# A change to a kernel

A Trainium2 kernel in Tile. Each change is traced through the code before it is run; then its result is given, and at the end why.

## The inputs

From the reference program:

~~~python
D_MODEL = 1024
BATCH = 1
SEQ = 1024
DEPTH = 1
HEAD_DIM = 64
GRID_W = 64
NA_HEADS = 8
NA_KH_MAX = 8
NA_KW = 16
NA_QCB = NA_KW
NA_SPAN = 2 * NA_KW
SW_HEADS = 8
SW_KV_HEADS = 2
SW_WINDOW = 128
SW_BLOCK = 128
T5_BUCKETS = 32
T5_MAX_DIST = 128
FFN_HIDDEN = -(-8 * D_MODEL // (3 * 256)) * 256
A_W = NA_HEADS * HEAD_DIM
B_QW = SW_HEADS * HEAD_DIM
B_KVW = SW_KV_HEADS * HEAD_DIM
IN_WIDTHS = [A_W, A_W, A_W, B_QW, B_KVW, B_KVW, D_MODEL, D_MODEL]
IN_WIDTH = sum(IN_WIDTHS)
IN_SPLITS = list(np.cumsum(IN_WIDTHS)[:-1])
RMS_EPS = 1e-6
NEG_INF = -1e30
kernel_name = "hybrid_natten_swa_gated_encoder_block"
_drawn_inputs = setup_inputs
def setup_inputs(seed: int = 0) -> dict:
    key = jax.random.key(seed)
    ks = jax.random.split(key, 18)
    f32 = jnp.float32
    def w(k, shape, fan_in):
        return jax.random.normal(k, shape, f32) * fan_in ** -0.5
    def gain(k, shape):
        return 1.0 + 0.05 * jax.random.normal(k, shape, f32)
    return {
        "x": jax.random.normal(ks[0], (BATCH, SEQ, D_MODEL), f32),
        "norm_mix": gain(ks[1], (DEPTH, D_MODEL)),
        "w_in": w(ks[2], (DEPTH, D_MODEL, IN_WIDTH), D_MODEL),
        "q_norm_a": gain(ks[3], (DEPTH, HEAD_DIM)),
        "k_norm_a": gain(ks[4], (DEPTH, HEAD_DIM)),
        "rpb_a": 0.1 * jax.random.normal(ks[5], (DEPTH, 2 * NA_KH_MAX - 1, 2 * NA_KW - 1, NA_HEADS), f32),
        "q_norm_b": gain(ks[6], (DEPTH, HEAD_DIM)),
        "k_norm_b": gain(ks[7], (DEPTH, HEAD_DIM)),
        "sink_b": 1.0 + 0.5 * jax.random.normal(ks[8], (DEPTH, SW_HEADS), f32),
        "t5_table": 0.1 * jax.random.normal(ks[9], (T5_BUCKETS, SW_HEADS), f32),
        "w_branch_a": w(ks[10], (DEPTH, A_W, D_MODEL), A_W),
        "w_branch_b": w(ks[11], (DEPTH, B_QW, D_MODEL), B_QW),
        "w_out": w(ks[12], (DEPTH, D_MODEL, D_MODEL), D_MODEL),
        "norm_ffn": gain(ks[13], (DEPTH, D_MODEL)),
        "w_gate": w(ks[14], (DEPTH, D_MODEL, FFN_HIDDEN), D_MODEL),
        "w_up": w(ks[15], (DEPTH, D_MODEL, FFN_HIDDEN), D_MODEL),
        "w_down": w(ks[16], (DEPTH, FFN_HIDDEN, D_MODEL), FFN_HIDDEN),
    }
def setup_inputs(seed=0):
    import zlib
    import numpy as np
    out = dict(_drawn_inputs(seed))
    spreads = {}
    factors = {'norm_mix': 5.489,
     'q_norm_a': 8.0,
     'k_norm_a': 8.0,
     'rpb_a': 6.878,
     'q_norm_b': 8.0,
     'k_norm_b': 8.0,
     'sink_b': 8.0,
     't5_table': 8.0,
     'norm_ffn': 6.508}
    for name, (base, spread) in spreads.items():
        noise = np.random.default_rng([zlib.crc32(name.encode()), seed]).standard_normal(out[name].shape)
        drawn = base * np.exp(spread * noise) if base else spread * noise
        out[name] = __import__('jax').numpy.asarray(drawn.astype(out[name].dtype))
    for name, factor in factors.items():
        out[name] = (out[name] * factor).astype(out[name].dtype)
    return out
~~~

## The kernel

This version passes the check below. Parts that the changes do not touch are left out, as marked.

~~~python
from contextlib import ExitStack
import numpy as np
import concourse.bass as bass
import concourse.tile as tile
from concourse import mybir
from concourse.masks import make_identity
from concourse._compat import with_exitstack
F32 = mybir.dt.float32
# ... lines 9 to 14 stand in the diff
T = 1024
D = 1024
FFN = 2816
# ... lines 18 to 23 stand in the diff
        return ((128 * idx, 128), (512 + 128 * idx, 128), (1024 + 128 * idx, 128)), 2, 2
    return ((1536 + 256 * idx, 256), (2048 + 64 * idx, 64), (2176 + 64 * idx, 64)), 4, 1
@with_exitstack
def block_kernel(ctx, tc, x, xt, xo, small, w_qkv, w_gates, rpb, t5, w_branch, w_out, w_gate, w_up, w_down,
                 onehot, namask, out):
    nc = tc.nc
    P = 128
    cst = ctx.enter_context(tc.tile_pool(name="cst", bufs=1))
    big = ctx.enter_context(tc.tile_pool(name="big", bufs=1))
    wp = ctx.enter_context(tc.tile_pool(name="wp", bufs=1))
    hx = ctx.enter_context(tc.tile_pool(name="hx", bufs=1))
    psp = ctx.enter_context(tc.tile_pool(name="psp", bufs=1, space=bass.MemoryType.PSUM))
    drp = ctx.enter_context(tc.tile_pool(name="drp", bufs=1, space=bass.MemoryType.DRAM))
# ... lines 37 to 39 left out
    def bank(tag, name):
        return psp.tile([P, 512], F32, tag=tag, name=name, bufs=BANKS[tag])
    def f(ap):
        return ap.bitcast(F32)
    def split(hi, lo, src, eng=None, scale=None):
        if scale is None:
            a = nc.scalar.copy(hi, src)
            b = (eng or nc.vector).tensor_tensor(lo, src, f(hi), ALU.subtract)
        else:
            a = nc.scalar.activation(hi, src, AF.Copy, scale=scale)
            b = nc.vector.scalar_tensor_tensor(lo, src, scale, f(hi), op0=ALU.mult, op1=ALU.subtract)
        return a.ins, b.ins
    NWU = 8
    def w_hi(name):
        return wp.tile([P, 512], F32R, tag="whi", name=name + "h", bufs=NWU)
    def w_lo(name):
        return wp.tile([P, 512], F32R, tag="wlo", name=name + "l", bufs=NWU)
    def w_stage(name):
        return wp.tile([P, 1024], F32, tag="wst", name=name + "s", bufs=2)
    def slot_u(nm, dt=F32):
        return big.tile([P, T], dt, tag="U", name=nm, bufs=8)
    def slot_v(nm, dt=F32):
        return big.tile([P, T], dt, tag="V", name=nm, bufs=8)
    def operand(tag, nm):
        z = big.tile([P, 2, 512], F32R, tag=tag, name=nm, bufs=16 if tag == "H" else 8)
        return z[:, 0, :], z[:, 1, :]
    sum_rows = {}
    def load_pair(j, room, put):
        sum_rows[j] = [room(f"x{z}{j}") for z in "eo"]
        for a, z in enumerate(sum_rows[j]):
            put(z, xt[tok(2 * j + a), :])
    def half_cols(h):
        return slice(h * 512, h * 512 + 512)
    LO, HI = half_cols(0), half_cols(1)
# ... lines 74 to 77 left out
    def temp2(nm):
        return hx.tile([P, 1024], F32, tag="T", name=nm, bufs=2)
    def tok(t):
        return slice(t * P, (t + 1) * P)
    ident = cst.tile([P, P], F32, name="ident")
    make_identity(nc, ident)
    mhalf = cst.tile([P, 16], F32, name="mhalf")
    nc.gpsimd.memset(mhalf, -0.5)
    cols = cst.tile([P, 28], F32, name="cols")
    gmix = cols[:, 0:8]
# ... lines 88 to 90 left out
    gffn = cols[:, 20:28]
    h = [[None, None] for k in range(8)]
    for e, c in ((0, 1), (0, 0), (1, 0), (1, 1)):
        for k in range(e, 8, 2):
            h[k][c] = operand("H", f"h{k}_{c}")
    xts = [[(slot_v if c else slot_u)(f"x{c}_{j}").rearrange("p (k t) -> p k t", k=2) for j in range(4)]
# ... lines 97 to 102 stand in the diff
        if kk is None:
            nc.sync.dma_start(xts[c][j], xo[row:row + P, :].rearrange("p (k t) -> p k t", k=2))
        else:
            row += kk * HD
            nc.sync.dma_start(xts[c][j][:, kk, :], xo[row:row + HD, :].rearrange("r (a t) -> (r a) t", a=2))
    def feature(k, c):
        split(*h[k][c], xts[c][k // 2][:, k % 2, :], scale=gmix[:, k:k + 1])
    rows = {}
    def load_rows(t):
        rows[t] = slot_u(f"rows{t}")
        nc.sync.dma_start(rows[t], x[tok(t), :])
    def row_squares(*which):
        for t in which:
            nc.scalar.activation(rows[t], rows[t], AF.Square, accum_out=rows_rs[:, t:t + 1])
    def row_norm(c):
        d = slice(4 * c, 4 * c + 4)
# ... lines 119 to 124 stand in the diff
    def wide_norm(c, ps):
        spread(ps, rows_rs[:, 4 * c:4 * c + 4])
        nc.scalar.copy(wide_rs[c], ps)
    def load_small():
        nc.scalar.dma_start(cols, small)
# ... lines 130 to 135 stand in the diff
    load_x(0, 0, 0)
    o_dram = drp.tile([16 * P, T], F32, name="o_dram")
    swe = drp.tile([8, 512], F32, name="swe")
    nae = drp.tile([64, 744], F32, name="nae")
    g_dram = drp.tile([32 * P, 512], F32, name="g_dram")
    y_dram = drp.tile([9 * P, 512], F32, name="y_dram")
# ... lines 142 to 144 left out
    vnat = drp.tile([2 * T, HD], F32, name="vnat")
    class GroupWeights:
        def __init__(self, gi, spare=()):
            self.gi, self.spare = gi, spare
            self.st, self.his, self.los = [], [], []
        def load(self, u):
            run(self.loads(u))
        def loads(self, u):
            st = (self.spare[u - 2] if self.spare and u > 1 else w_stage(f"wg{self.gi}_{u}"))[:, :768]
            self.st.append(st.rearrange("p (k c) -> p k c", k=2))
            row = (4 * self.gi + u) * P
            for k in ((0, 1), (1, 2)) if self.gi == 0 and u < 2 else ((0, 2),):
                c = slice(384 * k[0], 384 * k[1])
                nc.sync.dma_start(st[:, c], w_qkv[row:row + P, c])
                yield
        def split(self, k):
            hi, lo = w_hi(f"wg{self.gi}_{k}"), w_lo(f"wg{self.gi}_{k}")
            src = self.st[k // 2][:, k % 2, :]
            if self.gi == 0 and k < 2:
                nc.vector.tensor_copy(hi[:, :384], src)
                nc.vector.tensor_tensor(lo[:, :384], src, f(hi[:, :384]), ALU.subtract)
            else:
                split(hi[:, :384], lo[:, :384], src, nc.gpsimd if k % 2 and self.gi > 1 else nc.vector)
            self.his.append(hi)
# ... lines 169 to 175 left out
    groups = {}
# ... lines 177 to 183 left out
                pending.pop(0)()
    def projection(gi, weights, pending, after=None):
        kind, idx = order[gi]
        ap = att["pool"]
        b = "a" if kind == "na" else "b"
        _, nq, nk = group_columns(kind, idx)
# ... lines 190 to 200 stand in the diff
            if gi:
                for part in parts:
                    att["split"] = part()().ins
            else:
                for low in [part() for part in parts]:
                    low()
        def layout(s0):
            sw = kind == "sw"
            def rev_put(z, own, oth, src, g):
                if sw:
                    def to(z, rows):
                        return z[rows, :].rearrange("p (b r h x) -> p b r h x", b=8, r=2, h=2)[:, :, :, 1 - s0 // 4, :]
                    src = src.rearrange("p (b r x) -> p b r x", b=8, r=2)[:, :, ::-1, ::-1]
                else:
                    def to(z, rows):
                        return z[rows, s0 * P:(s0 + 4) * P].rearrange("p (b x) -> p b x", b=4)
                    src = src.rearrange("p (b x) -> p b x", b=4)[:, :, ::-1]
                hi_of, lo_of = to(z, own), to(z, oth)
                nc.scalar.activation(hi_of, src, AF.Copy, scale=g)
                return lambda: nc.vector.scalar_tensor_tensor(lo_of, src, g, f(hi_of), op0=ALU.mult, op1=ALU.subtract)
            def spot(tp, rows, j):
                return tp[rows, :].rearrange("p (r s c) -> p s r c", s=4, r=16)[:, j] if sw else tp[rows, tok(j)]
            def rows16(z):
                return z.rearrange("p (r x) -> p r x", r=16) if sw else z
            def put(z, rows):
                if not sw:
                    return z[rows, s0 * P:(s0 + 4) * P]
                return z[rows, :].rearrange("p (r h x) -> p r h x", r=16, h=2)[:, :, s0 // 4, :]
            def put_both(z, own, oth, src, g):
                nc.scalar.activation(put(z, own), rows16(src), AF.Copy, scale=g)
                return lambda: nc.vector.scalar_tensor_tensor(put(z, oth), rows16(src), g, f(put(z, own)),
                                                              op0=ALU.mult, op1=ALU.subtract)
            def pair(p_):
                tq = bank("pj" if gi or not s0 else "t", f"tq{gi}_{s0}_{p_}")
                for j in range(4):
                    nc.tensor.transpose(spot(tq, slice(0, P), j), qns[s0 + j][:, tok(p_)], ident)
                both([lambda e=e, own=own, oth=oth: rev_put(q[2 * p_ + e], own, oth, tq[own, :], gq[b][own, :])
                      for e, (own, oth) in enumerate(SIDES)])
            def keys():
                tk = bank("pj" if gi else "o", f"tk{gi}_{s0}")
                for j in range(4):
                    nc.tensor.transpose(spot(tk, slice(0, nk * HD), j), qns[s0 + j][:, nq * HD:nqk], ident)
                both([lambda e=e, own=own, oth=oth: put_both(k1[e], own, oth, tk[own, :], gk[b][own, :])
                      for e, (own, oth) in enumerate(SIDES[:nk])])
                for e, (own, oth) in enumerate(SIDES[:nk]):
                    for c in ([slice(0, T)] if s0 and kind == "sw" else
                              [slice(s0 * P, s0 * P + 512)] if kind == "na" else []):
                        nc.sync.dma_start(f(k2[e][oth, c]), f(k1[e][own, c]))
                        nc.sync.dma_start(f(k2[e][own, c]), f(k1[e][oth, c]))
            def done():
# ... lines 251 to 259 stand in the diff
            lh, ll = (z[:, tok(t % 4)] for z in h[k][t // 4])
            for n in which:
                nc.tensor.matmul(ps[:, :384], (lh, lh, ll)[n], (his, los, his)[n][k][:, :384],
                                 start=(k == 0 and n == 0), stop=(k == 7 and n == 2))
        def squares(tiles):
            n, t0 = len(tiles), tiles[0][0]
            behind = ExitStack()
            if n == 1 and t0 == 4 and kind == "na":
                behind.enter_context(tc.issue_after(att["split"]))
            ss = ap.tile([P, 16], F32, tag="ss", name=f"ss{gi}_{t0}", bufs=4)[:, :n * nh]
            norms = ss.rearrange("p (t h) -> p t h", h=nh)
            for i, (t, ps) in enumerate(tiles):
                qn = ap.tile([P, 320], F32, tag="qn", name=f"qn{gi}_{t}", bufs=7)
                nc.scalar.activation(qn[:, :nqk], ps[:, :nqk], AF.Square)
                nc.vector.tensor_reduce(norms[:, i], qn[:, :nqk].rearrange("p (h e) -> p h e", e=HD),
                                        axis=AX.X, op=ALU.add)
                qns.append(qn)
            if n == 1:
                nc.gpsimd.tensor_scalar(ss, ss, 1.0, rows_eps[:, t0:t0 + 1], op0=ALU.mult, op1=ALU.add)
            else:
                nc.gpsimd.tensor_tensor(norms, norms, rows_eps[:, t0:t0 + n].unsqueeze(2).to_broadcast([P, n, nh]),
                                        ALU.add)
# ... lines 282 to 316 stand in the diff
                nc.vector.tensor_mul(qns[t][:, :nqk].rearrange("p (h e) -> p h e", e=HD),
                                     ps[:, :nqk].rearrange("p (h e) -> p h e", e=HD),
                                     norms[:, i].unsqueeze(2).to_broadcast([P, nh, HD]))
            pending.extend(layout(t - 3) if t % 4 == 3 else [])
        def finish(tiles):
            state = squares(tiles)
            values_out(tiles)
            scalings(*state)
        if gi == 0:
            done = []
            for c in range(2):
                banks = [bank(*z) for z in ((("pj", "pj0_0"), ("pj", "pj0_1"), ("pj", "pj0_2"), ("o", "pj0_3")),
                                            (("s", "pj0_4"), ("s", "pj0_5"), ("t", "pj0_6"), ("t", "pj0_7")))[c]]
                for k in range(8):
                    if not c and k < 4:
                        for part in range(3):
                            for j in range(4):
                                multiply(banks[j], j, k, (part,))
                        for j in range(4):
                            yield 0.489
                        continue
                    for j in range(4):
                        multiply(banks[j], 4 * c + j, k)
                        if c and k in (5, 6) and j == 1:
                            pop(pending)
                        yield 0.489
# ... lines 343 to 349 stand in the diff
                        row_squares(4, 5)
                done += banks
            for k in range(6, 8):
                after.split(k)
            row_squares(6, 7)
            row_norm(1)
            state = squares([(t, done[t]) for t in range(4, 8)])
            values_out(state[0])
            att["scalings"] = lambda: scalings(*state)
            return
# ... lines 360 to 367 stand in the diff
                        scalings(*held)
                        held = ()
                if after and t == 6 and k in (3, 7):
                    after.load(k // 4)
                if after and t == 7 and k:
                    after.split(k - 1)
# ... lines 374 to 376 left out
            if gi == 1 and t < 2:
                held = squares([(t, ps)])
                values_out(held[0])
                if t == 0:
                    att["scalings"]()
                    scalings(*held)
            else:
                finish([(t, ps)])
            if after and t == 7:
                after.split(7)
    def load_units(nm, src, n):
        st = w_stage(nm)
# ... lines 389 to 391 left out
        for u in range(n // 4):
            hi, lo = w_hi(f"{nm}_{u}"), w_lo(f"{nm}_{u}")
# ... lines 394 to 396 left out
    def product(ps, blocks, moving):
        n = len(blocks)
        for k, ((wh, wl), (mh, ml)) in enumerate(zip(blocks, moving)):
            nc.tensor.matmul(ps, wh, mh, start=(k == 0), stop=False)
            nc.tensor.matmul(ps, wh, ml, start=False, stop=False)
            nc.tensor.matmul(ps, wl, mh, start=False, stop=(k == n - 1))
            yield 0.648
    def run(gen):
        for _ in gen:
            pass
    def gate_weights(br, d):
        return load_units(f"wg{br}{d}", w_gates[tok(8 * br + d), :], 8)
    def gate_rows(d, br, half):
        row = (4 * d + 2 * br + half) * P
        return g_dram[row:row + P, :]
    def plain_gate(d, br, wg, step=None, room=()):
        for half in range(2):
            pg = bank("pj", f"pg{d}_{br}_{half}")
            for k, cost in enumerate(product(pg, wg, [h[k][half] for k in range(8)])):
# ... lines 416 to 418 left out
            raw = room[half] if room else wp.tile([P, 512], F32, tag=("whi", "wlo")[half],
                                                  name=f"graw{d}_{br}_{half}", bufs=NWU)
            nc.vector.tensor_mul(raw, pg, wide_rs[half])
            nc.sync.dma_start(gate_rows(d, br, half), raw)
# ... lines 423 to 427 left out
    def filler(pending):
        for gi in range(1, len(order)):
            for i, cost in enumerate(projection(gi, weights[gi], pending, weights.get(gi + 1))):
# ... lines 431 to 434 left out
        for i, (d, br) in enumerate(todo[:3]):
            def step(half, k):
                if i == 0 and not half and k in (1, 4):
                    wide_norm(k // 4, bank("pj", f"wide{k}"))
                if (i, half, k) == (1, 0, 0):
                    load_pair(0, slot_v, dma)
                at_step = 16 * i + 8 * half + k
                if at_step == 32:
                    load_pair(1, slot_v, dma)
                if at_step in range(29, 37) or at_step in range(40, 48):
                    if at_step in (29, 40):
                        j = at_step // 40
                        g22 = early.setdefault("g22", slot_u("g22h") if not j else None)
# ... lines 448 to 459 left out
            yield from plain_gate(d, br, wg, step)
# ... lines 461 to 464 left out
    def row_sums(j, g22):
        (b11, b12), (b21, b22) = (halves(z) for z in sum_rows[j])
        ga, gb = (gmix[:, 2 * j + a:2 * j + a + 1] for a in range(2))
        t1, t2 = halves(temp2(f"ta{j}"))
        t3, t4 = halves(temp2(f"tb{j}"))
        def put(p, t, scale=None):
            mv[p][j] = operand("U" if p in (5, 6) else "V", f"hs{p}_{j}")
            split(*mv[p][j], t, scale=scale)
        nc.vector.tensor_tensor(t1, b12, b11, ALU.subtract)
# ... lines 474 to 476 left out
        nc.scalar.activation(g22, b22, AF.Copy, scale=gb)
        nc.vector.scalar_tensor_tensor(t2, t1, ga, g22, op0=ALU.mult, op1=ALU.subtract)
# ... lines 479 to 481 left out
        nc.vector.scalar_tensor_tensor(t3, b12, ga, g22, op0=ALU.mult, op1=ALU.subtract)
# ... lines 483 to 485 left out
        nc.vector.scalar_tensor_tensor(t4, b21, gb, t2, op0=ALU.mult, op1=ALU.add)
# ... lines 487 to 491 left out
    spare = {0: [slot_u("wst2"), slot_u("wst3")], 1: [slot_v("wst4"), slot_v("wst5")]}
    weights = {gi: GroupWeights(gi, spare.get(gi, ())) for gi in range(len(order))}
    idle = bank("o", "idle")
    def warm_up(n):
        for i in range(n):
            nc.tensor.transpose(idle[:, tok(i % 4)], ident, ident)
    warm_up(15)
    with tc.tile_pool(name="at", bufs=1) as ap:
        att["pool"] = ap
        def window_table():
            oh = ap.tile([P, 512], F32, tag="bias", name="oh", bufs=2)[:40, :]
            ohr = ap.tile([P, 512], F32R, tag="bias", name="ohr", bufs=2)[:40, :]
# ... lines 504 to 506 left out
            nc.vector.tensor_copy(t5s[32:40, :], ident[32:40, 32:40])
# ... lines 508 to 523 left out
                nc.sync.dma_start(nae[8 * h:8 * h + 8, :].rearrange("p (a b) -> p a b", b=24),
                                  bass.AP(src.tensor, src.offset, [[1, 8], [31, 31], [1, 24]]))
        def load_bias(hd):
            kind, h = hd["kind"], hd["h"]
            bt = hd["table"] = ap.tile([P, 768], F32, tag="bias", name=f"b{kind}{h}", bufs=2)
            if kind == "sw":
# ... lines 530 to 536 stand in the diff
        def bias_table(hd):
            bt = hd["table"]
            if hd["kind"] == "sw":
                return lambda qb: bt[:, 128:384] if qb == 0 else (bt[:, 0:256] if qb == 7 else bt[:, 0:384])
            v = hd["raw"].rearrange("p (a d b) -> p d a b", a=16, d=3)
            for o in (0, 384):
                ins = (nc.gpsimd if hd is not heads[0] else nc.vector).tensor_tensor(
                    bt[:, o:o + 384].rearrange("p (d a b) -> p d a b", d=3, a=16), v,
                    bt[:, o:o + 384].rearrange("p (d a b) -> p d a b", d=3, a=16), ALU.add)
                if hd is not heads[0]:
                    tc.keep_in_program_order(ins)
            return lambda qb: bt[:, 512:768] if qb == 0 else (bt[:, 384:640] if qb == 7 else bt[:, 0:384])
        heads = []
        for gi, (kind, idx) in enumerate(order):
            nq, nk = (2, 2) if kind == "na" else (4, 1)
            heads += [dict(gi=gi, kind=kind, hl=hl, kl=hl * nk // nq, h=idx * nq + hl, nq=nq, O={}, E={}, P={})
# ... lines 553 to 559 stand in the diff
            s = bank("s", "s" + nm_)
            qs = q[hd["hl"]][:, tok(qb)]
            ks = slice(b0 * P, b0 * P + n)
            nc.tensor.matmul(s[:, :n], qs, k1[hd["kl"]][:, ks], start=True, stop=False)
            nc.tensor.matmul(s[:, :n], qs, k2[hd["kl"]][:, ks], start=False, stop=True)
            E = ap.tile([P, 386], F32, tag="E", name="E" + nm_, bufs=3)
            nm = ap.tile([P, 2], F32, tag="nm", name="nm" + nm_, bufs=4)
            sw = hd["kind"] == "sw"
            sk = nsink[:, hd["h"]:hd["h"] + 1]
            att["bound"] = nc.vector.tensor_tensor_reduce(E[:, :n], s[:, :n], hd["bias"](qb), -1.0, sk if sw else 1e30,
                                           ALU.add, ALU.min, nm[:, 0:1]).ins
            m = n
            if sw:
                nc.gpsimd.tensor_copy(E[:, n:n + 1], sk)
                m = n + 1
            att["high"] = nc.scalar.activation(E[:, :m], E[:, :m], AF.Exp, bias=nm[:, 0:1], scale=-1.0,
# ... lines 576 to 585 stand in the diff
            nc.sync.dma_start(turned.rearrange("p (r c) -> p r c", c=P), parts.rearrange("p r a c -> p (r a c)"), transpose=True)
        def store_half(hd, half):
            if not half:
# ... lines 589 to 604 stand in the diff
                a, z = max(q0, half * 4), min(q1, half * 4 + 3)
                first = half not in hd["O"]
# ... lines 607 to 621 stand in the diff
        fill_it = filler(pending)
        done_chunks = [0.0, 0]
        def fill(target):
            done_chunks[0] = max(done_chunks[0], target)
            while done_chunks[1] < done_chunks[0]:
                if next(fill_it, None) is None:
                    done_chunks[1] = 1 << 30
                done_chunks[1] += 1
        steps = [(hd, qb) for hd in heads for qb in range(8)]
        n = len(steps)
        blocks = [(hd, kb) for hd in heads for kb in range(8)]
# ... lines 633 to 673 left out
        for i, _ in enumerate(projection(0, weights[0], pending, weights[1])):
# ... lines 675 to 679 left out
        for gi, (kind, _) in enumerate(order):
            due.append(64 * gi + (26 if gi == 0 else 18 if kind == "sw" else 12))
# ... lines 682 to 685 left out
        for g in range(n + LP):
            before = plan[g - 1] if g else due[0]
            if g < n:
                hd, qb = steps[g]
                while hd["gi"] not in ready:
# ... lines 691 to 693 left out
                scores(hd, qb)
# ... lines 695 to 708 left out
    hp = ctx.enter_context(tc.tile_pool(name="hp", bufs=1, reuse_waits="tile"))
    def scratch(nm):
        return hp.tile([P, 512], F32, tag="S", name=nm, bufs=2)
    def weight_sum(nm):
        return hp.tile([P, 512], F32, tag="ws", name=nm, bufs=6)
    def scratch2(nm):
        return hp.tile([P, 1024], F32, tag="e4", name=nm, bufs=4)
    def w_stage2(nm):
        return hp.tile([P, 1024], F32, tag="wf", name=nm, bufs=2)
# ... lines 718 to 720 left out
    def in_turn(*gens):
        gens = list(gens)
        while gens:
            gens = [g for g in gens if next(g, gens) is not gens]
    def bank_sets():
        return [{b: bank(t, f"bank{b}{i}") for b, t in zip("XYVZ", tags)}
                for i, tags in enumerate((("s", "pj", "s", "pj"), ("t", "pj", "t", "o")))]
    chain = [att["high"], att["low"]]
    def in_chain(hi, lo, src, sums=lambda: None):
        with ExitStack() as line:
            for ins in chain:
                line.enter_context(tc.issue_after(ins))
            sums()
            chain[:] = split(hi, lo, src)
    class Seven:
        turn = 0
        def __init__(self, nm, a, n, mv, sets, early=False):
            self.nm, self.n, self.mv, self.early = nm, n, mv, early
# ... lines 739 to 741 left out
            s = [None] + [weight_sum(f"s{i}{nm}")[:, :n * P].rearrange("p (j c) -> p j c", c=P) for i in range(1, 5)]
            self.sums = {1: (s[1], a21, a22, ALU.add), 2: (s[2], a11, s[1], ALU.subtract),
                         3: (s[3], a21, a11, ALU.subtract), 4: (s[4], a12, s[2], ALU.add)}
            self.src = {1: a11, 2: a12, 3: s[4], 4: a22, 5: s[1], 6: s[2], 7: s[3]}
            self.parts = {}
        def add_up(self, *which):
            for i in which:
                if i in self.sums:
                    nc.vector.tensor_tensor(*self.sums.pop(i))
        def prepare(self, p):
            if p not in self.parts:
                hi, lo = self.parts[p] = w_hi(f"{self.nm}_{p}"), w_lo(f"{self.nm}_{p}")
                in_chain(*(z[:, :self.n * P].rearrange("p (j c) -> p j c", c=P) for z in (hi, lo)), self.src[p],
                         lambda: self.add_up(*{5: (1,), 6: (1, 2), 7: (3,), 3: (1, 2, 4)}.get(p, ())))
            return self.parts[p]
        def step(self, p, rows=None):
            hi, lo = self.prepare(p)
            z = {1: "X", 2: "X", 5: "V", 6: "Z" if self.early else "Y", 3: "Y"}.get(p, "Z")
            ps = self.banks[z]
            for j in range(self.n) if rows is None else rows:
                bh, bl = self.mv[p][j]
                first, end = j == 0 and (p in (1, 5) or self.early and p == 3), j == self.n - 1
                nc.tensor.matmul(ps, hi[:, tok(j)], bh, start=first, stop=False, skip_group_check=True)
                nc.tensor.matmul(ps, hi[:, tok(j)], bl, start=False, stop=False, skip_group_check=True)
                nc.tensor.matmul(ps, lo[:, tok(j)], bh, start=False, stop=end, skip_group_check=True)
            if p == 1 or p == 6 and not self.early:
                self.copied = nc.scalar.copy(self.banks["Z" if self.early or p == 6 else "Y"], ps).ins
    class TokenSums(dict):
        def __init__(self, nm, b11, b12, b22, ga=None, gb=None, then=lambda t: None):
            t1, self.t2 = halves(temp2(f"ta{nm}"))
            t3, self.t4 = halves(temp2(f"tb{nm}"))
            self.gb, t2 = gb, self.t2
            self.update({1: (b11, ga), 5: (t1, ga), 6: (t2, None), 7: (t3, None)})
            nc.vector.tensor_tensor(t1, b12, b11, ALU.subtract)
            if ga is None:
                self[3] = (b22, None)
                nc.vector.tensor_tensor(t2, t1, b22, ALU.subtract)
                nc.vector.tensor_tensor(t3, b12, b22, ALU.subtract)
            else:
                g22 = scratch(f"g22{nm}")
                self[3] = (g22, None)
                nc.scalar.activation(g22, b22, AF.Copy, scale=gb)
                nc.vector.scalar_tensor_tensor(t2, t1, ga, g22, op0=ALU.mult, op1=ALU.subtract)
                then(self)
                nc.vector.scalar_tensor_tensor(t3, b12, ga, g22, op0=ALU.mult, op1=ALU.subtract)
        def rest(self, b21):
# ... lines 788 to 790 left out
            else:
                nc.vector.scalar_tensor_tensor(self.t4, b21, self.gb, self.t2, op0=ALU.mult, op1=ALU.add)
            return self
    def gate_loads(d):
        st = [w_stage(f"ga{d}"), w_stage2(f"gb{d}")]
        for br in range(2):
            (nc.sync.dma_start if d < 4 else dma)(st[br], w_gates[tok(8 * br + d), :])
        return Seven(f"g{d}", [two(z) for z in st], 4, mv, sets, early=d < 4)
    def gate_pair(d, order, then={}):
        s = pairs[d]
        ga, gb, p5 = scratch2(f"go{d}_0"), scratch2(f"go{d}_1"), temp2(f"gp{d}")
        x, y, v, z = (s.banks[b] for b in "XYVZ")
        def out(br, half, dst, src):
            nc.vector.tensor_mul(dst, src, wide_rs[half])
            dma(gate_rows(d, br, half), dst)
# ... lines 806 to 809 left out
        for p in order:
# ... lines 811 to 815 left out
            elif p == 5:
                nc.scalar.copy(p5[:, LO], v)
# ... lines 818 to 840 left out
    run(plain_gate(1, 0, last_gate[0], room=halves(slot_u("graw"))))
# ... lines 842 to 848 left out
    def load_o(r0, half):
        for r in range(r0, r0 + 4):
            o_rows[r, half] = hi, lo = operand("H", f"o{r}_{half}")
            for part, z in enumerate((hi, lo)):
                dma(f(z), o_dram[tok(8 * part + r), half_cols(half)])
    def split_o(r0, half):
        for r in range(r0, r0 + 4):
            hi, lo = o_rows[r, half]
            both = scratch(f"os{r}_{half}")
# ... lines 858 to 866 left out
    def load_branch(d):
        st = w_stage(f"wb{d}")
        for br in (1, 0):
            dma(st[:, half_cols(br)], w_branch[tok(d), half_cols(br)])
        for br in (1, 0):
            hi, lo = w_hi(f"wb{br}{d}"), w_lo(f"wb{br}{d}")
            in_chain(hi, lo, st[:, half_cols(br)])
            wb[d, br] = [(hi[:, tok(k)], lo[:, tok(k)]) for k in range(4)]
    def load_sg(d, half):
        for br in (1, 0):
            z = sgs[d, half, br] = weight_sum(f"sg{d}_{half}_{br}")
            dma(z, gate_rows(d, br, half))
# ... lines 879 to 907 left out
    for n, (d, half) in enumerate(turns):
        j, c = d // 2, half_cols(half)
# ... lines 910 to 913 left out
        for br in (1, 0):
            sg = sgs[d, half, br]
            with tc.issue_after(last_copy):
                nc.scalar.activation(sg, sg, AF.Sigmoid)
        for br in (1, 0):
            pb = bank(RING[(2 * n + 1 - br) % 8], f"pb{d}_{br}_{half}")
            sg = sgs[d, half, br]
            run(product(pb, wb[d, br], [o_rows[4 * br + r, half] for r in range(4)]))
            if br:
# ... lines 923 to 926 left out
        if half == 0:
            p = 2 if d % 2 else 1
            my[p][j] = operand("U" if p == 1 else "V", f"y{p}_{j}")
# ... lines 930 to 932 left out
            elif d == 7:
                my[7], my[3] = ([operand("H", f"y{p}_{i}") for i in range(4)] for p in (7, 3))
                for m, q in enumerate((7, 3)):
# ... lines 936 to 940 left out
        elif d % 2:
            (b11, b12), (b21, b22) = halves(y[d - 1]), halves(y[d])
            t = TokenSums(f"y{j}", b11, b12, b22).rest(b21)
            for p in (5, 6):
                my[p][j] = operand("U" if p == 5 else "V", f"y{p}_{j}")
                split(*my[p][j], t[p][0])
            for m, p in enumerate((7, 3, 4)):
# ... lines 948 to 962 left out
    def prefetch_ffn(i):
        if i >= NF:
            return prefetch_down(i - NF)
        st = [w_stage(f"wg{i}_"), w_stage2(f"wu{i}_")]
# ... lines 967 to 983 left out
    def out_row(i, a):
        r[i, a] = scratch2(f"r{i}_{a}")
# ... lines 986 to 991 left out
    BACK = (5, 6, 7, 3, 2, 4)
    def kept(n, j):
        return j == 3 or j == 2 and n < 3
    def fetch(*what):
        for n, j in what:
            mx.setdefault(BACK[n], {})[j] = operand("UUVVHH"[n], f"f{BACK[n]}_{j}")
# ... lines 998 to 1000 left out
    def feed(*what):
        for n, j in what:
            hi, lo = mx[BACK[n]][j]
            src, scale = raw_t[j][BACK[n]]
            split(hi, lo, src if kept(n, j) else f(lo), scale=scale)
# ... lines 1006 to 1011 left out
    def out_pair(i, order, then={}):
# ... lines 1013 to 1017 left out
        def done(a, half, bank_):
# ... lines 1019 to 1021 left out
        def squares(a, half):
            c = half_cols(half)
            if i or (a, half) not in ((0, 0), (1, 1)):
                sq = scratch(f"sq{i}_{a}_{half}")
                nc.scalar.activation(sq, ra[a][:, c], AF.Square)
                return lambda: nc.vector.tensor_add(both_sums[half], both_sums[half], sq)
            nc.scalar.activation(both_sums[half], ra[a][:, c], AF.Square)
            return lambda: None
# ... lines 1030 to 1102 left out
    def ffn_norm(half, ss):
        for j in range(4):
            nc.tensor.transpose(ss[:, tok(j)], both_sums[half][:, tok(j)], ident)
        rs = hp.tile([P, 4], F32, tag="rs", name=f"rs{half}", bufs=2)
# ... lines 1107 to 1117 left out
    us = {}
# ... lines 1119 to 1123 left out
        for _ in range(3):
# ... lines 1125 to 1148 left out
    def first_products(a, b):
        a11, a12, a21, a22 = (z.src[1][:, 2 * m:2 * m + 2] for z in (a, b) for m in range(2))
        sums = [weight_sum(f"sq{z}{a.nm}").rearrange("p (u j c) -> p u j c", u=2, c=P) for z in range(2)]
        s1, s2, s3, s4 = (z[:, u] for z in sums for u in range(2))
        def parts(z, src, cols=512, then=lambda: None):
# ... lines 1154 to 1200 left out
        us[i] = scratch2(f"u{i}")
# ... lines 1202 to 1248 left out
    rs = [ffn_norm(half, sets[half]["V"]) for half in range(2)]
# ... lines 1250 to 1254 left out
    for half in range(2):
# ... lines 1256 to 1260 left out
    for _ in hidden(2):
# ... lines 1262 to 1267 left out
    for i in range(4, NF, 2):
        first = first_products(hid[i], hid[i + 1])
# ... lines 1270 to 1304 left out
def _shape_constants():
# ... lines 1306 to 1317 left out
    tiles = []
# ... lines 1319 to 1324 left out
    return onehot, np.ascontiguousarray(np.concatenate(tiles, axis=1)[::-1])
_INS = ["x", "xt", "xo", "small", "w_qkv", "w_gates", "rpb_a", "t5_table", "w_branch", "w_out",
        "w_gate", "w_up", "w_down"]
def _small(inputs):
    parts = [np.asarray(inputs["norm_mix"])[0].reshape(8, 128).T]
    for name in ("q_norm_a", "k_norm_a", "q_norm_b", "k_norm_b"):
        parts.append(np.tile(np.asarray(inputs[name])[0], 2)[:, None])
    parts.append(np.broadcast_to(np.asarray(inputs["sink_b"]), (128, 8)))
    parts.append(np.asarray(inputs["norm_ffn"])[0].reshape(8, 128).T)
    return np.concatenate(parts, axis=1)
def _blocks(w, width=128):
    rows, cols = w.shape
    w = w.reshape(rows // 128, 128, cols // width, width).transpose(2, 1, 0, 3)
    return w.reshape(-1, rows // 128 * width)
def _weights(inputs):
    w = {name: np.asarray(inputs[name])[0] for name in
         ("w_in", "w_branch_a", "w_branch_b", "w_out", "w_gate", "w_up", "w_down")}
    groups = [np.concatenate([w["w_in"][:, off:off + n] for off, n in group_columns(*z)[0]], axis=1) for z in order]
# ... lines 1343 to 1354 left out
def kernel(**inputs):
# ... lines 1356 to 1359 left out
    def add(name, a):
        a = np.ascontiguousarray(a)
        arrays[f"in_{name}_dram"] = a
        args.append(nc.dram_tensor(f"in_{name}_dram", a.shape, mybir.dt.from_np(a.dtype), kind="ExternalInput").ap())
# ... lines 1364 to 1380 left out
    args.append(nc.dram_tensor("out_0_dram", (D, T), F32, kind="ExternalOutput").ap())
# ... lines 1382 to 1386 left out
~~~

## The check

Each version is built for the chip and then run in the instruction-level simulator with its race detector on. The run must end, and the outputs must be finite and agree with the reference within bounds. A version can fail by a data race, a semaphore race, a deadlock, NaN or inf, wrong values, a read of memory that it has not written, or a refusal by the build. The simulator fills memory that was never written with NaN and refuses most reads of bytes that still belong to an earlier tile. Tile gives a tile its slot at its first write; tiles of one tag take their slots in the order in which the code first writes them, while other ready work may be reordered; a deadlock over slots is found when the kernel is built.

## Change 1, to the kernel above

~~~diff
--- before.py
+++ after.py
@@ -9,6 +9,7 @@
 F32R = mybir.dt.float32r
 F16 = mybir.dt.float16
 BF16 = mybir.dt.bfloat16
+I32 = mybir.dt.int32
 AF = mybir.ActivationFunctionType
 ALU = mybir.AluOpType
 AX = mybir.AxisListType
@@ -18,6 +19,7 @@
 HD = 64
 NEG = -1e30
 EPS = 1e-6
+VS = 2.0 ** -54
 order = [("na", 0), ("sw", 0), ("na", 1), ("sw", 1), ("na", 2), ("na", 3)]
 def group_columns(kind, idx):
     if kind == "na":
@@ -97,6 +99,8 @@
            for c in range(2)]
     rows_rs = cst.tile([P, 8], F32, name="rows_rs")
     rows_eps = cst.tile([P, 8], F32, name="rows_eps")
+    rows_vs = cst.tile([P, 8], F32, name="rows_vs")
+    ones = cst.tile([P, 1], BF16, name="ones")
     wide_rs = [cst.tile([P, 512], F32, name=f"wide_rs{c}") for c in range(2)]
     def load_x(c, j, kk=None):
         row = (4 * c + j) * P
@@ -119,6 +123,7 @@
         nc.gpsimd.tensor_scalar(rows_rs[:, d], rows_rs[:, d], 1.0 / D, EPS, op0=ALU.mult, op1=ALU.add)
         nc.gpsimd.tensor_scalar(rows_eps[:, d], rows_rs[:, d], HD * EPS, 1.0, op0=ALU.mult, op1=ALU.mult)
         nc.gpsimd.tensor_tensor(rows_rs[:, d], rows_rs[:, d], mhalf[:, 0:4], ALU.pow)
+        nc.gpsimd.tensor_scalar(rows_vs[:, d], rows_rs[:, d], VS, 1.0, op0=ALU.mult, op1=ALU.mult)
     def spread(ps, rs):
         for j in range(4):
             nc.tensor.transpose(ps[:, tok(j)], rs[:, j:j + 1].to_broadcast([P, P]), ident)
@@ -130,6 +135,7 @@
         nc.vector.tensor_scalar_mul(nsink, nsink, -1.0)
         for b in "ab":
             nc.vector.tensor_scalar_mul(gk[b], gk[b], HD ** 0.5)
+    nc.gpsimd.memset(ones, 1.0)
     warm = cst.tile([P, 1], F32, name="warm")
     nc.scalar.activation(warm, mhalf[:, 0:1], AF.Exp)
     load_small()
@@ -190,11 +196,17 @@
         nh, nqk = nq + nk, (nq + nk) * HD
         his, los = weights.his, weights.los
         q = [slot_u(f"q{gi}_{j}", F32R) for j in range(nq)]
-        v = [(slot_u if kind == "na" else slot_v)(f"v{gi}_{j}").bitcast(BF16)[:, :8 * 3 * HD].rearrange(
-            "p (t a e) -> p t a e", a=3, e=HD) for j in range(nk)]
+        nv = nk * HD
+        room = (slot_u if kind == "na" else slot_v)(f"v{gi}")
+        v = room.bitcast(F16)[:, :16 * nv].rearrange("p (t j a e) -> p t j a e", j=nk, a=2, e=HD)
+        spare = slot_u(f"sq{gi}") if kind == "na" else room[:, 512:]
+        sq = spare[:, :4 * nv].bitcast(BF16).rearrange("p (k c) -> p k c", c=nv)
+        twice = spare[:, 4 * nv:6 * nv].rearrange("p (j a e) -> p j a e", j=nk, a=2)
+        wide = spare[:, 6 * nv:7 * nv].rearrange("p (j e) -> p j e", e=HD)
+        out_scale = ap.tile([P, 2], F32, tag="us", name=f"us{gi}", bufs=3)
         k1 = [slot_v(f"k1{gi}_{j}", F32R) for j in range(nk)]
         k2 = [slot_v(f"k2{gi}_{j}", F32R) for j in range(nk)]
-        groups[gi] = (q, k1, k2, v)
+        groups[gi] = (q, k1, k2, v, out_scale)
         qns, late_v = [], []
         SIDES = [(slice(e * HD, e * HD + HD), slice(HD - e * HD, 2 * HD - e * HD)) for e in range(2)]
         def both(parts):
@@ -251,9 +263,9 @@
                 if s0 == 4:
                     if late_v:
                         rest = late_v.pop()
-                        nc.scalar.copy(v[0][:, :, 0, :], rest)
-                        nc.vector.tensor_tensor(rest, rest, v[0][:, :, 0, :], ALU.subtract)
-                        thirds(v[0], slice(0, 8), rest)
+                        nc.vector.tensor_tensor(rest, rest, wide.to_broadcast([P, 8, HD]), ALU.mult)
+                        nc.scalar.copy(v[:, :, 0, 0], rest)
+                        nc.vector.tensor_tensor(v[:, :, 0, 1], rest, v[:, :, 0, 0], ALU.subtract)
                     ready.add(gi)
             return [keys] + [lambda p_=p_: pair(p_) for p_ in range(nq // 2)] + [done]
         def multiply(ps, t, k, which=range(3)):
@@ -282,35 +294,43 @@
             nc.gpsimd.tensor_tensor(ss, ss, mhalf[:, :n * nh], ALU.pow)
             behind.close()
             return tiles, norms
-        def thirds(z, t, rest):
-            nc.gpsimd.tensor_copy(z[:, t, 1, :], rest)
-            nc.gpsimd.tensor_tensor(z[:, t, 2, :], rest, z[:, t, 1, :], ALU.subtract)
+        def column_squares(*which):
+            for k in which:
+                nc.scalar.activation(sq[:, k], f(his[k][:, nqk:384]), AF.Square, scale=gmix[:, k:k + 1])
+        def column_norms(ps):
+            for k in range(8):
+                nc.tensor.matmul(ps[:, 384:384 + nv], ones.to_broadcast([P, P]), sq[:, k],
+                                 start=k == 0, stop=k == 7, skip_group_check=True)
+            sums = ps[:, 384:384 + nv].rearrange("p (j e) -> p j e", e=HD).unsqueeze(2).to_broadcast([P, nk, 2, HD])
+            nc.vector.tensor_scalar(twice, sums, 1e-36, 1.0, op0=ALU.max, op1=ALU.mult)
+            bits = twice.bitcast(I32)
+            nc.vector.tensor_scalar(bits, bits, 1, 0x7F800000, op0=ALU.logical_shift_right, op1=ALU.bitwise_and)
+            nc.vector.reciprocal(wide, twice[:, :, 0])
+        def column_scales(ps):
+            for j in range(nk):
+                rows = twice[:, j].rearrange("p a e -> p (a e)")
+                nc.tensor.transpose(ps[:, 384:512], rows, ident)
+                nc.vector.tensor_scalar_mul(out_scale[:, j:j + 1], ps[:, 384:385], 2.0 ** -15 / VS)
         def values_out(tiles):
             behind = ExitStack()
             if len(tiles) == 1 and tiles[0][0] == 4 and kind == "na":
                 behind.enter_context(tc.issue_after(att["split"]))
             for t, ps in tiles:
-                rs = rows_rs[:, t:t + 1]
+                vs = ap.tile([P, 2 * HD], F32, tag="vs", name=f"vs{gi}_{t}", bufs=2)[:, :nv]
                 if kind == "na":
-                    for j in range(nk):
-                        nc.scalar.activation(v[j][:, t, 0, :], ps[:, nqk + j * HD:nqk + j * HD + HD], AF.Copy, scale=rs)
+                    vs = vs.rearrange("p (j e) -> p j e", e=HD)
+                    nc.vector.tensor_tensor(vs, ps[:, nqk:384].rearrange("p (j e) -> p j e", e=HD), wide, ALU.mult)
+                    nc.scalar.activation(v[:, t, :, 0], vs, AF.Copy, scale=rows_vs[:, t:t + 1])
+                    nc.vector.scalar_tensor_tensor(v[:, t, :, 1], vs, rows_vs[:, t:t + 1], v[:, t, :, 0],
+                                                   op0=ALU.mult, op1=ALU.subtract)
                 else:
-                    vs = ap.tile([P, 2 * HD], F32, tag="vs", name=f"vs{gi}_{t}", bufs=2)[:, :HD]
-                    nc.scalar.activation(vs, ps[:, nqk:384], AF.Copy, scale=rs)
+                    nc.scalar.activation(vs, ps[:, nqk:384], AF.Copy, scale=rows_vs[:, t:t + 1])
                     dst = vnat[idx * T + t * 8:idx * T + t * 8 + 1, :]
                     nc.sync.dma_start(bass.AP(dst.tensor, dst.offset, [[64 * HD, 16], [HD, 8], [1, HD]]), vs)
                     if t == 7:
                         vr = slot_v(f"vr{gi}")[:, :512].rearrange("p (b e) -> p b e", e=HD)
                         nc.sync.dma_start(vr, vnat[idx * T:(idx + 1) * T, :].rearrange("(b p) e -> p b e", p=P))
                         late_v.append(vr)
-            for t, ps in tiles if kind == "na" else ():
-                rest = ap.tile([P, 2 * HD], F32, tag="vs", name=f"vr{gi}_{t}", bufs=2)
-                for j in range(nk):
-                    part = rest[:, j * HD:j * HD + HD]
-                    nc.vector.scalar_tensor_tensor(part, ps[:, nqk + j * HD:nqk + j * HD + HD],
-                                                   rows_rs[:, t:t + 1], v[j][:, t, 0, :],
-                                                   op0=ALU.mult, op1=ALU.subtract)
-                    thirds(v[j], t, part)
             behind.close()
         def scalings(tiles, norms):
             for i, (t, ps) in enumerate(tiles):
@@ -343,7 +363,14 @@
                     if c and k == 2:
                         row_squares(0, 1, 2, 3)
                         row_norm(0)
-                        finish(list(enumerate(done)))
+                        state = squares(list(enumerate(done)))
+                        scalings(*state)
+                    if c and k == 4:
+                        column_norms(done[0])
+                        column_scales(done[1])
+                        values_out(state[0])
+                    if c and k in (2, 3):
+                        column_squares(*range(4 * k - 8, 4 * k - 4))
                     for u in {4: (0, 1, 2, 3), 5: (4,), 7: (5,)}.get(k, ()) if c else ():
                         after.split(u)
                     if c and k == 6:
@@ -360,8 +387,14 @@
         held = ()
         for t in range(8):
             ps = bank("pj", f"pj{gi}_{t}")
+            if not t:
+                column_squares(*range(8))
             for k in range(8):
                 multiply(ps, t, k)
+                if not t and k == 7:
+                    column_norms(ps)
+                if t == 1 and k == 7:
+                    column_scales(ps)
                 if (t, k) in ((2, 3), (2, 6)) if gi == 1 and t < 4 else (t % 4, k) in ((0, 6), (1, 3), (2, 2)):
                     pop(pending)
                     if held and k == 6:
@@ -530,7 +563,7 @@
                 src = swe[h:h + 1, 0:384]
                 nc.sync.dma_start(bt[:, :384], bass.AP(src.tensor, src.offset, [[1, P], [1, 384]]))
                 return
-            hd["raw"] = ap.tile([P, 384], F32, tag="braw", name=f"br{kind}{h}", bufs=1)
+            hd["raw"] = temp2(f"br{kind}{h}")[:, :384]
             src = nae[8 * h:8 * h + 1, 0:384]
             nc.sync.dma_start(hd["raw"], bass.AP(src.tensor, src.offset, [[24, 16], [744, 8], [1, 384]]))
             nc.sync.dma_start(bt, namask)
@@ -553,7 +586,7 @@
                       for hl in range(nq)]
         flipped = ap.tile([P, 22 * 2 * P], F16, name="flipped")
         def scores(hd, qb):
-            q, k1, k2, v = groups[hd["gi"]]
+            q, k1, k2 = groups[hd["gi"]][:3]
             nm_ = f"{hd['gi']}_{hd['hl']}_{qb}"
             b0, b1 = max(0, qb - 1), min(7, qb + 1)
             n = (b1 - b0 + 1) * P
@@ -576,10 +609,10 @@
                                                accum_out=nm[:, 1:2]).ins
             nc.vector.reciprocal(nm[:, 1:2], nm[:, 1:2])
             nc.gpsimd.tensor_scalar(nm[:, 1:2], nm[:, 1:2], 32768.0, 1.0, op0=ALU.mult, op1=ALU.mult)
-            F = ap.tile([P, 3, 2, P], F16, tag="F", name="F" + nm_, bufs=3)
+            F = ap.tile([P, 3, 2, P], F16, tag="F", name="F" + nm_, bufs=4)
             parts = F[:, b0 - qb + 1:b1 - qb + 2]
             blocks_of = E[:, :n].rearrange("p (r c) -> p r c", c=P)
-            nc.gpsimd.tensor_scalar(parts[:, :, 0], blocks_of, nm[:, 1:2], 1.0, op0=ALU.mult, op1=ALU.mult)
+            nc.scalar.activation(parts[:, :, 0], blocks_of, AF.Copy, scale=nm[:, 1:2])
             att["low"] = nc.vector.scalar_tensor_tensor(parts[:, :, 1], blocks_of, nm[:, 1:2], parts[:, :, 0],
                                                         op0=ALU.mult, op1=ALU.subtract).ins
             turned = flipped[:, (2 * qb + b0) * 256:(2 * qb + b1 + 1) * 256]
@@ -589,16 +622,16 @@
                 hd["of"] = ap.tile([P, T], F32, tag="of", name=f"of{hd['gi']}_{hd['hl']}", bufs=1)
             of, O = hd["of"], hd["O"][half]
             if hd["kind"] == "na":
-                nc.scalar.activation(of[:, half_cols(half)], O, AF.Copy, scale=1 / 32768)
+                nc.scalar.activation(of[:, half_cols(half)], O, AF.Copy, scale=groups[hd["gi"]][4][:, hd["kl"]:hd["kl"] + 1])
             else:
                 nc.scalar.activation(of.rearrange("p (s r c) -> p r s c", r=16, s=8)[:, 8 * half:8 * half + 8],
-                                     O.rearrange("p (r s c) -> p r s c", r=8, s=8), AF.Copy, scale=1 / 32768)
+                                     O.rearrange("p (r s c) -> p r s c", r=8, s=8), AF.Copy, scale=groups[hd["gi"]][4][:, hd["kl"]:hd["kl"] + 1])
             if half:
                 row = ((0 if hd["kind"] == "na" else 8) + hd["h"]) * HD
                 for part in range(2):
                     nc.sync.dma_start(o_dram[part * D + row:part * D + row + HD, :], of[part * HD:part * HD + HD, :])
         def values(hd, block):
-            v = groups[hd["gi"]][3][hd["kl"]]
+            v = groups[hd["gi"]][3]
             for half, kb in {0: (), 1: ((0, 0), (0, 1)), 5: ((1, 3), (1, 4), (1, 5))}.get(
                     block, ((block // 5, block),)):
                 q0, q1 = max(0, kb - 1), min(7, kb + 1)
@@ -607,15 +640,14 @@
                 if first:
                     hd["O"][half] = bank("o", f"o{hd['gi']}_{hd['hl']}_{half}")
                 last = kb == (4, 7)[half]
-                for i, (piece, plane) in enumerate(((slice(0, 2), 0), (slice(0, 2), 1), (slice(2, 3), 0))):
-                    lhs = v[:, kb, piece].rearrange("p a e -> p (a e)")
-                    rows = lhs.shape[1]
+                lhs = v[:, kb, hd["kl"]].rearrange("p a e -> p (a e)")
+                for plane in range(2):
                     at = [(2 * qq + kb) * 256 + plane * P for qq in range(a, z + 1)]
                     moving = flipped[:, at[0]:at[-1] + P]
                     moving = bass.AP(moving.tensor, moving.offset + P - 1,
                                      [list(moving.ap[0]), [512, z + 1 - a], [-1, P]])
-                    nc.tensor.matmul(hd["O"][half][:rows, (a - half * 4) * P:(z + 1 - half * 4) * P], lhs, moving,
-                                     start=first and i == 0, stop=last and i == 2,
+                    nc.tensor.matmul(hd["O"][half][:, (a - half * 4) * P:(z + 1 - half * 4) * P], lhs, moving,
+                                     start=first and not plane, stop=last and plane == 1,
                                      skip_group_check=True)
                 if last:
                     store_half(hd, half)
~~~

### Trace

1. Hunks in order.
- `I32`, `VS = 2**-54`: constants.
- `rows_vs` [P,8] F32 and `ones` [P,1] BF16 in `cst`; `row_norm` writes `rows_vs`; GpSimd memsets `ones`.
- `projection`: V becomes one F16 hi/lo tile `room`. `sq`, `twice` and `wide` live in `spare` (tag U for na, `room[:, 512:]` for sw); `out_scale` has tag `us`, bufs 3.
- `done`: late sw V is scaled by `wide` and split into F16.
- `thirds` is removed. `column_squares`, `column_norms` and `column_scales` use PSUM columns 384..512. `values_out` is rewritten (tag `vs`).
- Group 0: `finish` is split over k=2,3,4.
- Groups 1..5: squares at t=0, norms at (0,7), scales at (1,7).
- `hd["raw"]` moves to tag T; F bufs 3→4; the high part of F moves to ScalarE.
- `store_half` scales by `out_scale`; `values` runs two matmuls instead of three.

2. Do the views fit a 1024-word slot? For na, nk=2 and nv=128. `v` takes 2048 F16 = 4 KiB, the whole slot. `spare` uses 7·128 = 896 words: `sq` 0..512, `twice` 512..768, `wide` 768..896. For sw, nv=64: `v` is 1024 F16 = words 0..512, and `spare` covers words 512..960. All ranges are disjoint and in bounds. nqk is 256 for na and 320 for sw, so `nqk:384` has width nv in both cases.

3. Slot counts. The na groups still take two U tiles. The sw groups still take one V tile. `spare` dies after `values_out` at t=7, earlier than the old `v[1]`. First-write order does move: `sq` is now written at t=0. For gi=1, `room` (tag V) is first written by `column_squares` before t=0. V then holds k1, k2 of group 0 (4), `wst4`, `wst5` (2) and `room` (1), which is 7 of 8. The two stages free once `after.split(5)` and `split(7)` finish, and these precede group 1. For gi=3, V holds group 2's four k tiles, up to three from group 1 and `room`: 8 at most. Group 3's k1, k2 and `vr` come later, as before. For gi=2, U holds group 1's four q tiles, `v0`, possibly two q of group 0, and `sq2`: 8, where the old code held `v0_0` and `v0_1` at that point. No cycle follows from the printed lines.

4. Tag T now serves `raw`, bufs 2. The raw tile is read by the two adds in `bias_table` and then freed. `row_sums` takes both T slots (`ta`, `tb`). Its call site is left out, so an interleaving with `raw` cannot be traced.

5. Space in `at`: `braw` frees 1536 B. F gains 3·2·128·2 = 1536 B. `us` adds three tiny slots, and `cst` adds two tiny tiles. Growth is small and the total cannot be formed.

6. Who writes `rows_vs` before it is read? `row_norm(0)` runs at c=1, k=2; `values_out(state[0])` runs at k=4. `row_norm(1)` precedes `values_out` for tiles 4..7. `ones` is memset at the start. Both are covered.

7. Is `sq` complete before `column_norms`? At k=2, `range(0,4)`; at k=3, `range(4,8)`. The norms run at k=4, so all eight blocks exist. `his` of group 0 is complete since c=0. The whi tag has 8 slots, and `after.split(0..3)` at k=4 needs his[0..3]. Their last readers (`multiply` at k≤3 and the squares) are all emitted earlier.

8. PSUM groups. `column_norms` starts with `start=k == 0` in the bank whose projection occupies columns 0..384. The Trainium skill, "PSUM — Partial Sum Buffer", states that a first matmul clears written-bits over the bank but leaves the data. For gi≥1 the call follows `multiply(ps, 0, 7)`, the closing trip, so nothing accumulates there again. `done[0]` and `done[1]` closed at c=0. The transposes in `column_scales` at (1,7) likewise follow the last multiply. Columns 384..512 stay within the 512-word bank. For j=1 the transpose overwrites what j=0's `tensor_scalar_mul` read; it is the same tile, so Tile orders the write after the read and serializes same-bank accesses of different engines.

9. Bank lifetime in group 0. `scalings` at k=2 queues `layout(0)`. For gi=0, s0=0, `keys` takes bank "o" and `pair` takes "pj". Those banks are held by `pj0_0..3` until `values_out`, now at k=4. `pop(pending)` occurs at `k in (5, 6)`, after k=4. The release is emitted before the request.

10. For gi=1, `column_norms(ps)` at (0,7) writes `wide`; sw reads it only in `done`. For na, `finish` at t=0 follows it. `att["scalings"]` belongs to group 0 and does not touch `spare`. `twice` is read at (1,7) after being written at (0,7).

11. Magnitudes. gmix≈5.5 and w≈1/32, so the sum S=Σ(g·w)² ≈ 30, biased exponent 131, bits≈0x41F00000. Shifting right by 1 gives 0x20F80000. The mask leaves 0x20800000, exponent 65, value 2^-62. `wide`=2^62. The Trainium skill, "DVE: scalar operands, raw-bit mode, write accounting and state across instructions", states that shifts and AND are exact in bit mode with raw immediates. The normalised V has standard deviation 5.5. Times 2^62·2^-54=256 that is about 1400. In general the factor is 2^(73−⌊E/2⌋), and |v| ≤ 32·√S by Cauchy–Schwarz. For E=131, √S<5.66, so the bound is about 46,300. For E=132, √S<8 and the factor is 128, so the bound is 32,768. Both are under 65,504. The intermediate `vs` is about 2^67, finite in fp32. For sw, `vs`·2^-54 is about 3e-16, a normal fp32 number through DRAM.

12. Undoing the scale. O = Σ p·2^15 · v·2^-54/twice. `out_scale` = twice·2^-15·2^54, and the product is Σ p·v. The transpose puts `twice[j,a,e]` on partition a·64+e, matching O's rows from `lhs` "(a e)". All 128 partitions hold equal sums because the stationary is all ones. Since the scale is a power of two taken from the same `twice`, bf16 error in `sq` cancels. sw reads only column 0, since kl=0. `us` with bufs 3 covers the groups alive at once.

13. Precision and accumulation in `values`. [hi|lo]×plane 0 plus [hi|lo]×plane 1 gives about 22 bits. Both matmuls write all 128 rows, and `start` fires once per half. Columns first reached later find cleared bits and overwrite. In `done`, `wide` [P,1,64] broadcasts to [P,8,64], and the reordered rows do not matter because the scale is per column.

14. Operand legality. PSUM appears as at most one tensor input in each new VectorE instruction. GpSimd touches no PSUM. `ones.to_broadcast([P, P])` is a BF16 stationary with step 0; the Trainium skill, "TensorE: Matmul & The Clock Gate", allows column steps from −1,023 to 1,024 for fast weight load. Whether the builder accepts an int32 shift-and-mask, F16 views of an F32 tile, or `wide.to_broadcast` on a rank-3 view is not shown. The removed GpSimd lines carried tile dependencies, which Tile regenerates for the ScalarE copy.

15. No traced line leads to a certain fault. The remaining risks, in order: a build refusal of one of the new operands or for space, then a slot deadlock on U, V or T in unprinted scheduling lines. The riskiest traced access is `column_norms` starting a group in a live projection bank; `if not t and k == 7` after `multiply` closes it. The version is expected to pass.

Verdict before the run: it passes the check (chance of passing: 66 in 100).

### Result

The version passed the check. It also gave the right result on a Trainium2 chip.

## Why change 1 passed

A near version read memory that it had not written, or went out of bounds:

~~~text
RuntimeError: Attempt to read data for sbuf tensor sq0_284 (id: 83) accessed memory that's potentially conflicting with
  - rows0_231 (line 62, id: 68)
~~~

From that version to this one:

~~~diff
--- before.py
+++ after.py
@@ -370,6 +370,6 @@
                         column_scales(done[1])
                         values_out(state[0])
-                    if c and k in (3, 4):
-                        column_squares(*range(4 * k - 12, 4 * k - 8))
+                    if c and k in (2, 3):
+                        column_squares(*range(4 * k - 8, 4 * k - 4))
                     for u in {4: (0, 1, 2, 3), 5: (4,), 7: (5,)}.get(k, ()) if c else ():
                         after.split(u)
@@ -394,5 +394,5 @@
                 if not t and k == 7:
                     column_norms(ps)
-                if t == 1 and k == 5:
+                if t == 1 and k == 7:
                     column_scales(ps)
                 if (t, k) in ((2, 3), (2, 6)) if gi == 1 and t < 4 else (t % 4, k) in ((0, 6), (1, 3), (2, 2)):
~~~

The tightest place is the order of the new `sq` writes and reads in group 0. The `if c and k == 4:` block, with `column_norms(done[0])`, is traced before the `column_squares` line in the same trip. So all eight blocks of `sq` must be written by the end of k=3. `if c and k in (2, 3)` with `range(4 * k - 8, 4 * k - 4)` does that: blocks 0..3 at k=2, blocks 4..7 at k=3.

The near version used `k in (3, 4)` with `range(4 * k - 12, 4 * k - 8)`: blocks 0..3 at k=3, blocks 4..7 at k=4, after `column_norms`. The matmuls on `sq[:, 4]` to `sq[:, 7]` then have no earlier write of those bytes, words 256..512 of the tag U slot. Tile orders accesses to the same bytes as the code writes them, so the later squares do not come first. The message names `sq0` as the tile read and `rows0` as the conflicting tile, an earlier holder in tag U; it names no instruction, but `twice` and `wide` are written before they are read, so the only unwritten bytes read from `sq0` are blocks 4..7 of `sq`, read by the matmuls of `column_norms`. The other hunk, `column_scales` at k=5 against k=7, lies in the loop of groups 1..5 and does not touch `sq0`.

The rule comes from the code and the message: a read traced before its write gets the slot's old bytes. On a chip (not run) the column sums of group 0 would likely take in stale data.

The trace in hindsight. Step 7 decided it: `range(0,4)` at k=2 and `range(4,8)` at k=3 put all eight blocks ahead of the norms at k=4, exactly the order the near version lost.

Step 1 is false in one point: `column_squares` uses no PSUM; it reads `his[k]` and writes `sq`, both in SBUF, and only `column_norms` and `column_scales` use columns 384..512.

Step 3's counts of live U and V tiles rested partly on left-out lines (`pop`, the calls of `fill`); steps 4 and 5 left tag T and the space total open. The result settles these: the build found space and no slot deadlock. It also settles step 14: the builder accepted the int32 shift-and-mask, the F16 views and `wide.to_broadcast`, and the chip gave right values.

To carry over. When a change spreads the writes of a new buffer over loop trips and reads it whole at one trip, check the order of the `if` blocks inside that trip: every block must be written in code before the first read, not later in the same trip.
